# A change to a kernel

A Trainium2 kernel in raw Bass. Each change is traced through the code before it is run; then its result is given, and at the end why.

## The inputs

From the reference program:

~~~python
D_MODEL = 1024
BATCH = 1
SEQ = 1024
DEPTH = 1
D_MIX = D_MODEL
SB_HEAD_DIM = 64
D_SB = D_MIX // 2
SB_HEADS = D_SB // SB_HEAD_DIM
BLOCK_Q = 128
D_LRU = D_MIX // 4
LRU_BLOCKS = 4
LRU_BLOCK = D_LRU // LRU_BLOCKS
LRU_CONV_WIDTH = 4
LRU_C = 8.0
D_CONF = D_MIX // 4
CONF_CONV_WIDTH = 31
D_IN = 3 * D_SB + 2 * D_LRU + 2 * D_CONF
N_GROUPS = 4
EXPERTS_PER_GROUP = 8
N_EXPERTS = N_GROUPS * EXPERTS_PER_GROUP
TOP_K_FINE = 2
D_EXPERT = D_MODEL // 2
MOE_BLOCK = 256
EPS = 1e-6
DEPTH_2 = 2
GRID_W = 64
CTX_LEN = 256
DEEPNORM_ALPHA = (2 * DEPTH_2) ** 0.25
DEEPNORM_BETA = (8 * DEPTH_2) ** -0.25
LN_EPS = 1e-6
N_EVEN = (DEPTH_2 + 1) // 2
N_ODD = DEPTH_2 // 2
GLA_HEADS = 4
GLA_DK = 64
GLA_DV = 128
GLA_QK_W = GLA_HEADS * GLA_DK
GLA_V_W = GLA_HEADS * GLA_DV
GLA_GATE_RANK = 16
GLA_TAU = 16.0
GLA_CHUNK = 64
MLA_HEADS = 8
MLA_NOPE = 64
MLA_ROPE = 32
MLA_V = 64
MLA_Q_RANK = 256
MLA_KV_RANK = 128
MLA_V_W = MLA_HEADS * MLA_V
MLA_SCALE = (MLA_NOPE + MLA_ROPE) ** -0.5
def setup_inputs(seed=0):
    out = dict(first_inputs(seed))
    for name, value in second_inputs(seed + 1).items():
        if name != "x":
            out[name + "_2"] = value
    return out
def setup_inputs(seed=0):
    import zlib
    import numpy as np
    out = dict(_drawn_inputs(seed))
    spreads = {}
    factors = {'k_norm_g': 2.785,
     'lru_ba': 8.0,
     'lru_bx': 6.201,
     'conf_ln_b': 4.255,
     'conf_pw_b': 2.903,
     'ctx_2': 8.0,
     'c_ctx_2': 4.153,
     'ada_b_2': 5.148,
     'gla_b_2': 8.0,
     'gla_norm_g_2': 8.0,
     'mla_q_norm_g_2': 8.0,
     'mla_w_uq_2': 6.905,
     'mla_kv_norm_g_2': 8.0,
     'sgu_b_2': 4.841}
    for name, (base, spread) in spreads.items():
        noise = np.random.default_rng([zlib.crc32(name.encode()), seed]).standard_normal(out[name].shape)
        drawn = base * np.exp(spread * noise) if base else spread * noise
        out[name] = jnp.asarray(drawn.astype(out[name].dtype))
    for name, factor in factors.items():
        out[name] = (out[name] * factor).astype(out[name].dtype)
    return out
~~~

## The kernel

This version passes the check below. Parts that the changes do not touch are left out, as marked.

~~~python
from contextlib import ExitStack
import concourse.bass as bass
from concourse import mybir
F32 = mybir.dt.float32
F32R = mybir.dt.float32r
I32 = mybir.dt.int32
U32 = mybir.dt.uint32
ALU = mybir.AluOpType
ACT = mybir.ActivationFunctionType
AX = mybir.AxisListType.X
ADD, SUB, MUL, MAX, MIN = ALU.add, ALU.subtract, ALU.mult, ALU.max, ALU.min
EPS = 1e-6
# ... lines 13 to 15 left out
        self.sem, self.step, self.n, self.count = sem, step, 0, {}
    def up(self, *key):
        self.n += self.step
        assert not Signal.settled or self.count[key] == self.n, (self.sem, key)
        self.count[key] = self.n
        return self.sem, self.step
    def at(self, *key):
        return self.sem, self.count[key] if Signal.settled else self.count.get(key, 0)
class Later:
    def __init__(self, base, stage):
        self.base, self.stage = base, stage
    def up(self, *key):
        return self.base.up(self.stage, *key)
    def at(self, *key):
        return self.base.at(self.stage, *key)
# ... lines 31 to 42 left out
    def wait_ge(self, sem, value):
        if value > self.had.get(id(sem), 0):
            self.had[id(sem)] = value
            self.e.wait_ge(sem, value)
    def then(self, ins, sig, *key):
        ins.then_inc(*sig.up(*key))
        self.wait_ge(*sig.at(*key))
class Ring:
    def __init__(self, banks):
        self.banks, self.bank, self.before, self.empty = banks, {}, {}, {}
        self.start()
    def start(self):
        self.at, self.held = {}, {}
    def take(self, key, order):
        n = self.at.get(order, 0)
        self.at[order] = n + 1
# ... lines 59 to 61 left out
        self.before[key] = self.held.get(b)
        self.held[b] = key
        return self.banks[b]
    def ps(self, *key):
        return self.banks[self.bank[key]]
    def emptied(self, *key):
        return self.empty.get(self.before[key], [])
    def frees(self, key, *counts):
        self.empty[key] = list(counts)
# ... lines 71 to 73 left out
T = 1024
NT = 8
D = 1024
CAP = 128
NEXP = 32
NOV = 15
NBLK = NEXP + NOV
K4 = 256
DFT_SCALE = float((T * 128.0) ** -0.5)
def constants():
# ... lines 84 to 87 left out
    parts = {
        "ident": s == t, "ones": s + t >= 0, "bd64": same, "sltu": s < t, "glaf": same & (s <= t), "glar": same & (s >= t),
    }
    ang = np.arange(128) * 2.0 * np.pi / 128
    c2 = np.arange(128)[:, None] * np.arange(128)[None, :] % 128
    parts["perm"] = (s // 32 == t // 32) & (s % 32 == (t + 16) % 32)
# ... lines 94 to 100 stand in the diff
    n = np.arange(T)
    a = np.concatenate([(n // 64).astype(np.float32)[:, None] * inv, (n % 64).astype(np.float32)[:, None] * inv], 1)
    a = a.astype(np.float32)
    cos, sin = np.cos(a).T, np.sin(a).T
    rope_c = np.tile(np.concatenate([cos, cos]), (4, 1))
# ... lines 106 to 112 left out
    return {
        "k_small": np.ascontiguousarray(np.concatenate(flat, 1)),
        "k_rope": np.stack([rope_c, rope_s]).astype(np.float32),
        "k_dft": cn.astype(np.float32),
    }
def build(nc, A, out):
# ... lines 119 to 125 stand in the diff
    NC = at
    ctx = ExitStack()
    with ctx:
        MEM = ctx.enter_context(nc.sbuf_tensor("mem", [128, 401 * K4 // 2], F32))
        mem_at = nc.sbuf_base - 401 * K4 * 2
        CS = ctx.enter_context(nc.sbuf_tensor("cst", [128, NC - 256], F32))
        SM = ctx.enter_context(nc.sbuf_tensor("small", [128, 540], F32))
        PSM = ctx.enter_context(nc.psum_tensor("psm", [128, 8, 512], F32))
        PB = Ring([PSM[:, i, :] for i in range(8)])
        banks = PB.banks
        sigs = []
        def sig(name, step=1):
            sigs.append(Signal(ctx.enter_context(nc.semaphore(name)), step))
            return sigs[-1]
        def load(name):
            return sig(name, 16)
        def mem(kb, shape, p=128):
            n = 1
            for s in shape:
                n *= s
            o = round(kb * K4)
            ap = MEM[0:p, o:o + n]
            if len(shape) == 2:
                ap = ap.rearrange("p (a b) -> p a b", a=shape[0])
            if len(shape) == 3:
                ap = ap.rearrange("p (a b c) -> p a b c", a=shape[0], b=shape[1])
            return ap
        rounds = {}
        def rounded(kb, n):
# ... lines 155 to 158 left out
        def cst(name):
            o, n = constants_at[name]
            return CS[:, o:o + n]
        small_at = [0]
        def small(n):
            o = small_at[0]
            small_at[0] += n
            assert small_at[0] <= 540, small_at
            return SM[:, o:o + n]
        def mm(p, o, l, r, start, stop):
            return p.e.matmul(o, l, r, start=start, stop=stop, skip_group_check=True)
        def mm3(p, o, l, r, c, ls, rs, first, last):
            mm(p, o, l.hi[c][:, ls], r.hi[c][:, rs], first, False)
# ... lines 172 to 194 left out
        X = mem(0, [NT, D])
# ... lines 196 to 198 left out
        class Pieces:
            def __init__(self, name, pieces, loads):
# ... lines 201 to 203 left out
                slot = {}
# ... lines 205 to 209 left out
            def rows(self, kb, srcs, R, n):
# ... lines 211 to 231 left out
            def frees(self, i, count):
                self.free[i] = count
# ... lines 234 to 253 left out
        def piece(kb, src, col, n=256):
# ... lines 255 to 259 left out
        def proj3(p, key, w, col, src, t0, m=128, n=512):
# ... lines 261 to 275 left out
        class Turned:
# ... lines 277 to 337 left out
            def split_scalar(self, p):
                for q, c, m in self.blocks():
                    s_ = slice(512 * q, 512 * q + 128 * m)
# ... lines 341 to 355 left out
                p.e.tensor_scalar(src, src, self.scale[:, c:c + 1], self.shift[:, c:c + 1], MUL, ADD).then_inc(*self.dve.up("mod", q, c))
            def split_vector(self, p):
                p.wait_ge(*self.dve.at("norm", self.n // 2 * 2 - 1))
                for q, c, m in self.blocks():
                    s_ = slice(512 * q, 512 * q + 128 * m)
# ... lines 361 to 374 left out
        rows = mem(150, [256])
# ... lines 376 to 418 left out
            p.e.tensor_copy(ct, PB.ps("rows")[:, 0:94]).then_inc(*pro_dve.up("ct"))
# ... lines 420 to 448 left out
        in_pe, in_act, in_dve = sig("in_pe"), sig("in_act"), sig("in_dve")
# ... lines 450 to 694 left out
        AZ = (7,)
        def conf_tensor(p):
            for _ in range(62):
                yield
            for half in range(2):
                s0 = slice(512 * half, 512 * half + 512)
                cb = take(p, "cm", half, order=AZ)
# ... lines 702 to 707 left out
                cb = take(p, "cs", half, order=AZ)
# ... lines 709 to 715 left out
                for j in range(2):
                    cb = take(p, "cw", half, j, order=AZ)
# ... lines 718 to 792 left out
        def conf_pool(p):
            p.wait_ge(*pro_pe.at("rows"))
# ... lines 795 to 798 left out
        DV, DVD = mem(96, [NT, 512]), mem(TB, [NT, 512])
        STEP = rounded(162, 384)
        ITEMS = [(hp, qt) for hp in range(4) for qt in range(8)]
        N_AT = len(ITEMS)
        CHUNK = [(s, c) for s, (hp, qt) in enumerate(ITEMS) for c in range(1 + qt // 4)]
# ... lines 804 to 812 stand in the diff
        WL = [rounded(kb, 1024) for kb in (80, 84, 88, 92, 96, 100, 160, 164)]
# ... lines 814 to 823 stand in the diff
            p.wait_ge(*at_pe.at("t", N_AT - 1, 3))
            for i in range(NT):
                if i == 6:
                    p.wait_ge(*wo_dve.at(5))
                p.e.dma_start(X[:, i, :], xs[:, i, :]).then_inc(*x_in[i].up("again"))
        def steps_tensor(p):
            p.wait_ge(*at_act.at("step"))
# ... lines 831 to 856 left out
        def keys_tensor(p, s):
            hp, qt = ITEMS[s]
# ... lines 859 to 869 left out
        def turn_left_tensor(p, s):
            hp, qt = ITEMS[s]
# ... lines 872 to 881 left out
        def weighted_tensor(p, s):
            hp, qt = ITEMS[s]
# ... lines 884 to 890 left out
            for kb in range(2 * g + 2):
                parts = [(DV, 0, 256)] if kb < 2 * g else [(DVD, 0, 128), (DV, 128, 128)] if kb == 2 * g else [(DVD, 128, 128)]
# ... lines 893 to 898 left out
        def turn_left_copy(p, s):
            hp, qt = ITEMS[s]
# ... lines 901 to 934 left out
        def keep_scalar(p, s):
            hp, qt = ITEMS[s]
# ... lines 937 to 973 left out
        def left_vector(p, s):
            hp, qt = ITEMS[s]
            n = 128 * qt + 128
            p.wait_ge(*at_act.at("keep", CHUNK.index((s, qt // 4))))
            p.wait_ge(*at_pool.at("keep", s))
            for h in range(2):
                keep = KP[s % 3][:, h, 0:n][:, ::-1]
                p.e.tensor_tensor_scan(keep, keep, zero.broadcast_to([128, n]), 1.0, MUL, ADD).then_inc(*at_dve.up("left", s, h))
        def weighted_vector(p, s):
# ... lines 983 to 996 stand in the diff
                p.wait_ge(*at_act.at("keep", CHUNK.index((s, qt // 4))))
                p.e.affine_select(out=v, in_=v, compare_op=ALU.is_gt, fill=1.0, base=0, pattern=[[0, 2], [-1, 128]], channel_multiplier=1
                                  ).then_inc(*at_pool.up("keep", s))
# ... lines 1000 to 1067 left out
        def w_out_vector(p):
# ... lines 1069 to 1071 left out
            for i in range(NT):
                p.wait_ge(*x_in[i].at("again"))
                for q in range(2):
                    s_ = slice(512 * q, 512 * q + 512)
                    p.wait_ge(*wo_pe.at(i, q))
                    p.e.tensor_tensor(X[:, i, s_], PB.ps("wo", i, q), X[:, i, s_], ADD).then_inc(*wo_dve.up("x", i, q))
# ... lines 1078 to 1081 left out
                bn_row(p, n2_dve, i, X[:, i, :])
        ada_d = nc.dram_tensor("ada_d", [2, 2, 3072], F32).ap()
# ... lines 1084 to 1090 stand in the diff
        ada_pe, ada_act, ada_pool_ = sig("ada_pe"), sig("ada_act"), sig("ada_pool")
        def ada_pool(p):
# ... lines 1093 to 1102 left out
        def ada_fetch(p, i):
            g, k = i // 4, i % 4
            if i >= 5:
                p.wait_ge(*ada_pe.at(i - 5))
            if i == 5:
                p.wait_ge(*n2_pe.at("t", 0, 7))
# ... lines 1109 to 1127 left out
        def ada_tensor(p, i0, i1):
            for i in range(i0, i1):
                g, k = i // 4, i % 4
                ps = take_bank(p, 5 + g, "ada", g) if k == 0 else PB.ps("ada", g)
                if k == 0:
                    p.wait_ge(*ada_act.at("silu"))
                    p.wait_ge(*bias_in.at())
                    for j in range(4):
                        n = 4 * g + j
                        mm(p, ps[32 * j:32 * j + 32, :], cst("ident")[0:12, n:n + 1].broadcast_to([12, 32]), BIA, True, False)
                p.wait_ge(*ada_landed(i))
                for h in range(2):
                    for j in range(4):
                        last = mm(p, ps[32 * j:32 * j + 32, :], SCP[:, 2 * k + h, :], mem(ADA_AT[i][h], [2048])[:, 512 * j:512 * j + 512],
                                  False, k == 3 and h == 1)
                last.then_inc(*ada_pe.up(i))
        def ada_rows(p, g):
            p.wait_ge(*ada_pe.at(4 * g + 3))
            p.then(p.e.activation(ARW[g], PB.ps("ada", g), ACT.Copy), ada_act, "rows", g)
            PB.frees(("ada", g), ada_act.at("rows", g))
# ... lines 1148 to 1158 stand in the diff
        FEW = (0, 1, 2, 3, 4)
        wr_in, g2_in, h2_out, h2_rest_out = load("wr_in"), load("g2_in"), load("h2_out"), load("h2_rest_out")
        n2_pe, n2_act, n2_dve = sig("n2_pe"), sig("n2_act"), sig("n2_dve")
        def norm2_sync(p):
            p.wait_ge(*wo_pe.at(7, 1))
            p.e.dma_start(WR[:, :, 0:4], A["router_coarse"][0].rearrange("(p c) g -> p c g", c=8)).then_inc(*wr_in.up("c"))
# ... lines 1165 to 1172 stand in the diff
            p.wait_ge(*n2_act.at("rs"))
            p.wait_ge(*g2_in.at())
            for q in range(2):
                for j in range(4):
                    i = 4 * q + j
                    if i == 6:
                        p.wait_ge(*ada_pe.at(1))
                    p.e.scalar_tensor_tensor(H2[i], X[:, i, :], rs8[:, i:i + 1], G2R, MUL, MUL).then_inc(*n2_dve.up("h", i))
                for c in range(1, 8, 2):
                    p.wait_ge(*n2_pe.at("t", q, c))
                    p.e.tensor_copy(H2T[:, c, 512 * q:512 * q + 512], PB.ps("h2", q, c)).then_inc(*n2_dve.up("t", q, c))
                    PB.frees(("h2", q, c), n2_dve.at("t", q, c))
# ... lines 1185 to 1192 stand in the diff
                for j in range(4):
                    i = 4 * q + j
                    p.wait_ge(*n2_dve.at("h", i))
                    p.e.dma_start(h2d[128 * i:128 * i + 128, :], H2[i]).then_inc(*(h2_rest_out if q else h2_out).up(i))
                for c in range(0, 8, 2):
                    p.wait_ge(*n2_pe.at("t", q, c))
                    p.e.activation(H2T[:, c, 512 * q:512 * q + 512], PB.ps("h2", q, c), ACT.Copy).then_inc(*n2_act.up("t", q, c))
                    PB.frees(("h2", q, c), n2_act.at("t", q, c))
            p.wait_ge(*n2_pe.at("logits"))
# ... lines 1202 to 1204 left out
        def norm2_tensor(p):
            ada_tensor(p, 0, 2)
            for q in range(2):
                for c in range(8):
                    ps = take(p, "h2", q, c, order=FEW)
                    for j in range(4):
                        p.wait_ge(*n2_dve.at("h", 4 * q + j))
                        last = p.e.transpose(ps[:, 128 * j:128 * j + 128], H2[4 * q + j][:, c::8], cst("ident"))
                    last.then_inc(*n2_pe.up("t", q, c))
# ... lines 1214 to 1216 left out
            for c in range(8):
                for q in range(2):
                    p.wait_ge(*(n2_dve if c % 2 else n2_act).at("t", q, c))
                    last = mm(p, ps[64 * q:64 * q + 36, :], WR[:, c, :], H2T[:, c, 512 * q:512 * q + 512], c == 0, c == 7)
            last.then_inc(*n2_pe.up("logits"))
            p.wait_ge(*n2_act.at("logits"))
            for i in range(NT):
                q0 = 64 * (i // 4)
                ps = PB.ps("tokens", i // 4) if i % 4 else take(p, "tokens", i // 4, order=FEW)
# ... lines 1226 to 1232 stand in the diff
            for s in shape:
                n *= s
            ap = mem(rt_at[0], list(shape))
            rt_at[0] += n / 256
            return ap
        rt_pe, rt_act, rt_dve = sig("rt_pe"), sig("rt_act"), sig("rt_dve")
# ... lines 1239 to 1243 left out
        mc, ec, oc, sc, wg_ = tmp(8), tmp(8, 4), tmp(8, 4), tmp(8), tmp(8)
        mask, pen, LM = tmp(8, 32), tmp(8, 32), tmp(8, 32)
        m1, m2, o1, o2 = tmp(8), tmp(8), tmp(8, 32), tmp(8, 32)
        G1, G2 = small(8), small(8)
        e2, s2 = tmp(8), tmp(8)
# ... lines 1249 to 1263 stand in the diff
            p.then(p.e.tensor_tensor(o, o, iota, ADD), rt_dve, "at", *key)
            p.then(p.e.tensor_reduce(idx, o, AX, MIN), rt_dve, "first", *key)
            p.then(p.e.tensor_tensor(o, iota, bcast(idx, n), ALU.is_equal), rt_dve, "hot", *key)
        def router_vector(p):
            e = p.e
            p.wait_ge(*n2_pe.at("tokens"))
            for q in range(2):
                last = e.tensor_copy(L[:, 4 * q:4 * q + 4, :], PB.ps("tokens", q)[:, 0:144].rearrange("p (a b) -> p a b", a=4))
# ... lines 1272 to 1275 left out
            e.tensor_tensor(ec, LC, bcast(mc, 4), SUB).then_inc(*rt_dve.up("ec"))
            p.wait_ge(*rt_act.at("ec"))
# ... lines 1278 to 1302 left out
            p.wait_ge(*rt_pe.at("tot"))
# ... lines 1304 to 1312 left out
            p.then(e.tensor_tensor(BO, BO, cst("eidx"), SUB), rt_dve, "bo")
            p.wait_ge(*rt_pe.at("pos"))
# ... lines 1315 to 1317 left out
            p.then(e.tensor_tensor(OV, OV, BO.unsqueeze(1).broadcast_to([128, 8, 32]), MUL), rt_dve, "moved")
            p.then(e.tensor_tensor(PO, PO, OV, ADD), rt_dve, "slot")
            p.then(e.tensor_tensor(PO, PO, cst("eidx").unsqueeze(1).broadcast_to([128, 8, 32]), ADD), rt_dve, "place")
# ... lines 1321 to 1343 stand in the diff
            p.wait_ge(*rt_dve.at("d2"))
            p.e.activation(e2, e2, ACT.Exp).then_inc(*rt_act.up("e2"))
            for g in range(3):
                ada_rows(p, g)
        def router_tensor(p):
            ps = take(p, "pos", order=FEW)
            p.wait_ge(*rt_dve.at("oo"))
            mm(p, ps[:, 0:256], cst("sltu"), OO.rearrange("p a b -> p (a b)"), True, False)
            p.wait_ge(*rt_dve.at("pr", 7))
            mm(p, ps[:, 0:256], cst("ones"), PR.rearrange("p a b -> p (a b)"), False, True).then_inc(*rt_pe.up("pos"))
            ps = take(p, "tot", order=FEW)
            p.wait_ge(*rt_dve.at("tot"))
# ... lines 1356 to 1374 stand in the diff
        for e in range(NEXP):
            turns += [(e, UW), (e + 1, GW), (e, DW)]
        pieces, place = [], {}
        for e, (nm, c, n) in turns:
            if e < NEXP:
                for q in range(2):
                    r = slice(c // 2 * q, c // 2 * q + c // 2)
                    place[nm, e, q] = len(pieces)
# ... lines 1383 to 1389 stand in the diff
        HTB = [mem(56, [4, 128]), mem(58, [4, 128])]
        YBE = [mem(60, [1024]), mem(192, [1024])]
        XH = [[rounded(o + 2 * q, 512) for q in range(4)] for o in (40, 176)]
# ... lines 1393 to 1403 stand in the diff
        def gather(p, n):
# ... lines 1405 to 1424 stand in the diff
            for e in range(NEXP):
                product_tensor(p, e, 1, (lambda: turn_tensor(p, e + 1)) if e + 1 < NEXP else None)
                if e + 1 < NEXP:
# ... lines 1428 to 1431 left out
        def turn_tensor(p, n):
            k = n % 2
            p.wait_ge(*rows_in[k].at(n))
            for q in range(2):
# ... lines 1436 to 1438 left out
                last.then_inc(*moe_pe.up("x", n, q))
# ... lines 1440 to 1503 left out
        def product_scalar(p, n, v, middle):
# ... lines 1505 to 1508 left out
            if v == 0:
                p.wait_ge(*moe_pe.at("gu", n, 0, 1))
                if n >= 2:
                    p.wait_ge(*moe_dve.at("hd", n - 2))
                p.e.activation(SGB[n % 2], PB.ps("gu", n, 0), ACT.Silu).then_inc(*moe_act.up("silu", n))
                PB.frees(("gu", n, 0), moe_act.at("silu", n))
        def turn_hidden_scalar(p, n):
            p.wait_ge(*moe_pe.at("h", n))
            if n >= 2:
                p.wait_ge(*moe_pe.at("y", n - 2, 1, 1))
            p.e.activation(HH[n % 2][0], PB.ps("h", n), ACT.Copy).then_inc(*moe_act.up("h", n))
        def down_scalar(p, n):
            k = n % 2
            if n >= 2:
                p.wait_ge(*y_out[k].at(n - 2))
            for o in range(2):
# ... lines 1525 to 1532 stand in the diff
            product_vector(p, 0, 0, None)
            for e in range(NEXP):
                product_vector(p, e, 1, (lambda: turn_vector(p, e + 1)) if e + 1 < NEXP else None)
                if e + 1 < NEXP:
# ... lines 1537 to 1541 left out
        def turn_vector(p, n):
            for q in range(2):
                l = XH[n % 2][2 + q]
                p.wait_ge(*moe_act.at("x", n, q))
                if n >= 2:
                    p.wait_ge(*moe_pe.at("gu", n - 2, 1, 1))
                p.e.tensor_tensor(l, PB.ps("x", n, q), XH[n % 2][q].bitcast(F32), SUB).then_inc(*moe_dve.up("x", n, q))
                PB.frees(("x", n, q), moe_dve.at("x", n, q))
        def product_vector(p, n, v, middle):
# ... lines 1551 to 1554 left out
            if v == 1:
# ... lines 1556 to 1559 left out
                p.e.tensor_tensor(HDB[n % 2], PB.ps("gu", n, 1), SGB[n % 2], MUL).then_inc(*moe_dve.up("hd", n))
                PB.frees(("gu", n, 1), moe_dve.at("hd", n))
        def turn_hidden_vector(p, n):
            h, l = HH[n % 2]
            p.wait_ge(*moe_act.at("h", n))
            if n >= 2:
                p.wait_ge(*moe_pe.at("y", n - 2, 1, 1))
            p.e.tensor_tensor(l, PB.ps("h", n), h.bitcast(F32), SUB).then_inc(*moe_dve.up("h", n))
            PB.frees(("h", n), moe_dve.at("h", n))
        ov_pe, ov_act, ov_dve = sig("ov_pe"), sig("ov_act"), sig("ov_dve")
        ov_rows = [load("ov_rows0_in"), load("ov_rows1_in")]
        ov_w = [load("ov_gate_in"), load("ov_up_in"), load("ov_down_in")]
        ov_y = [load("ov_y0_out"), load("ov_y1_out")]
        past = sig("past_overflow")
        OVW = [mem(96, [8, 512]), mem(64, [8, 512]), mem(80, [4, 1024])]
        def overflow(p, name, body):
            p.wait_ge(*rt_dve.at("ei"))
            p.wait_ge(*moe_pe.at("y", NEXP - 1, 1, 1))
# ... lines 1578 to 1584 stand in the diff
                p.wait_ge(*ov_pe.at("y", NOV - 1, 1))
                for k in range(2):
                    p.wait_ge(*ov_y[k].at(NOV - 1 - (NOV - 1 - k) % 2))
# ... lines 1588 to 1599 left out
        def overflow_pool(p):
            for b in range(NOV):
                k = b % 2
# ... lines 1603 to 1610 stand in the diff
                p.wait_ge(*ov_rows[k].at(b))
                for q in range(2):
                    if b:
                        p.wait_ge(*ov_dve.at("x", b - 1, q))
# ... lines 1615 to 1617 left out
                for v in range(2):
                    p.wait_ge(*ov_w[v].at(b))
                    p.wait_ge(*ov_dve.at("x", b, 1))
                    if b:
                        p.wait_ge(*(ov_dve.at("hd", b - 1) if v else ov_act.at("silu", b - 1)))
# ... lines 1623 to 1625 left out
                p.wait_ge(*ov_dve.at("hd", b))
# ... lines 1627 to 1633 left out
                for q in range(2):
                    if b:
                        p.wait_ge(*(ov_act if q else ov_dve).at("y", b - 1))
# ... lines 1637 to 1639 left out
        def overflow_scalar(p):
            for b in range(NOV):
                k = b % 2
                p.wait_ge(*ov_pe.at("gu", b, 0))
                if b >= 2:
                    p.wait_ge(*ov_dve.at("hd", b - 2))
                p.e.activation(SGB[k], banks[2], ACT.Silu).then_inc(*ov_act.up("silu", b))
# ... lines 1647 to 1649 left out
                p.e.activation(HTB[k], banks[4].rearrange("p (a b) -> p a b", a=4), ACT.Copy).then_inc(*ov_act.up("h", b))
                p.wait_ge(*ov_pe.at("y", b, 1))
# ... lines 1652 to 1660 stand in the diff
                for q in range(2):
                    p.wait_ge(*ov_pe.at("x", b, q))
                    if b >= 2:
                        p.wait_ge(*ov_pe.at("gu", b - 2, 1))
                    p.e.tensor_copy(XTB[k][:, 4 * q:4 * q + 4, :], banks[q].rearrange("p (a b) -> p a b", a=4)
                                    ).then_inc(*ov_dve.up("x", b, q))
                p.wait_ge(*ov_pe.at("gu", b, 1))
                p.wait_ge(*ov_act.at("silu", b))
                if b >= 2:
                    p.wait_ge(*ov_pe.at("h", b - 2))
                p.e.tensor_tensor(HDB[k], banks[3], SGB[k], MUL).then_inc(*ov_dve.up("hd", b))
                p.wait_ge(*ov_pe.at("y", b, 0))
# ... lines 1673 to 1698 stand in the diff
                p.e.dma_start(x2d[i], X[:, i, :]).then_inc(*x2_out.up(i))
        gbc, gnc, qnc, kvc = small(4), small(1), small(2), small(1)
        cols_in, mods_in = load("cols2_in"), load("mods_in")
        SH, SCL = {}, {}
        for key in ("l0", "c0", "l1"):
# ... lines 1704 to 1721 left out
        def mods_pool(p):
# ... lines 1723 to 1728 left out
            for key, l, r in (("l0", 0, 0), ("c0", 0, 1), ("l1", 1, 0)):
                p.e.dma_start(SH[key], ada_d[l, r, 0:1024].rearrange("(p c) -> p c", c=8)).then_inc(*mods_in.up(key, 0))
# ... lines 1731 to 1736 stand in the diff
        def even_norms_vector(p):
# ... lines 1738 to 1770 left out
        for n_, key in enumerate(plain):
# ... lines 1772 to 1820 left out
        def even_tensor(p, norms):
# ... lines 1822 to 1835 left out
            none = iter(())
# ... lines 1837 to 1849 left out
        def even_elementwise(p, who, split, norms):
# ... lines 1851 to 1871 left out
            none = iter(())
# ... lines 1873 to 2450 left out
            p.then(p.e.tensor_reduce(NM[:, h:h + 1], scored(s), AX, MAX), ml_dve, "top", s)
# ... lines 2452 to 2465 left out
        class Post:
# ... lines 2467 to 2527 left out
            def vector(self, p):
                self.before(p)
                p.wait_ge(*self.rows_in[0].at())
                for i in range(NT):
                    p.wait_ge(*self.arrived(i))
                    for q in range(2):
                        s_ = slice(512 * q, 512 * q + 512)
# ... lines 2535 to 2797 left out
        def out_sync(p):
            for i in range(NT):
                p.wait_ge(*post1.pool.at("x", i))
                p.e.dma_start(od[:, i, :], X[:, i, :]).then_inc(*out_done.up(i))
            p.wait_ge(*out_done.at(7))
            p.wait_ge(*x2_out.at(7))
# ... lines 2804 to 2812 stand in the diff
        def sync(e):
# ... lines 2814 to 2827 left out
        def tensor(e):
# ... lines 2829 to 2833 left out
            attention_tensor(p, conf)
# ... lines 2835 to 2840 stand in the diff
            even_norms_tensor(p)
# ... lines 2842 to 2893 left out
        def gpsimd(e):
            p = On(e)
# ... lines 2896 to 2905 stand in the diff
        Signal.settled = False
# ... lines 2907 to 2912 left out
        block = ctx.enter_context(nc.Block())
# ... lines 2914 to 2934 left out
~~~

## The check

Each version is built for the chip and then run in the instruction-level simulator with its race detector on. The run must end, and the outputs must be finite and agree with the reference within bounds. A version can fail by a data race, a semaphore race, a deadlock, NaN or inf, wrong values, a read of memory that it has not written, or a refusal by the build. The simulator fills memory that was never written with NaN and refuses most reads of bytes that still belong to an earlier tile.

## Change 1, to the kernel above

~~~diff
--- before.py
+++ after.py
@@ -94,7 +94,9 @@
     u = np.arange(256)[None, :]
     parts["step"] = 1.0 * (s == u - 1) - 1.0 * (s == u)
     parts["iota"] = t + 0.0 * s
-    parts["tok"] = s + 128.0 * np.arange(8)[None, :]
+    token = s + 128.0 * np.arange(8)[None, :]
+    parts["tok"] = np.repeat(token + 1.0, 2, axis=1)
+    parts["row"] = np.repeat(2.0 * token + 1.0, 2, axis=1) + np.arange(16)[None, :] % 2
     parts["eidx"] = 128.0 * t[:, :32] + 0.0 * s
     parts["dftc"] = np.concatenate([np.cos(ang)[c2], np.sin(ang)[c2]], 1)
     inv = np.float32(10000.0) ** (-np.arange(8, dtype=np.float32) / 8)
@@ -119,7 +121,7 @@
     constants_at = {}
     at = 0
     for name, n in (("ident", 128), ("ones", 128), ("bd64", 128),
-                    ("sltu", 128), ("glaf", 128), ("glar", 128), ("perm", 128), ("step", 256), ("iota", 128), ("tok", 8), ("eidx", 32),
+                    ("sltu", 128), ("glaf", 128), ("glar", 128), ("perm", 128), ("step", 256), ("iota", 128), ("tok", 16), ("row", 16), ("eidx", 32),
                     ("dftc", 256)):
         constants_at[name] = (at, n)
         at += n
@@ -804,9 +806,7 @@
         TURNS = [(s, b) for s, (hp, qt) in enumerate(ITEMS) for b in range(1 + qt // 2)]
         at_pe, at_act, at_dve, at_pool = sig("at_pe"), sig("at_act"), sig("at_dve"), sig("at_pool")
         zero = small(1)
-        zrow = mem(44, [512])
-        ysl = nc.dram_tensor("ysl", [NBLK * 128, D], F32).ap()
-        ysl_zero, wo_in = load("ysl_zero"), [load("wo0_in"), load("wo1_in")]
+        wo_in = [load("wo0_in"), load("wo1_in")]
         w_o = A["w_out"][0].rearrange("(j p) n -> p j n", p=128)
         WO = [mem(kb, [1024]) for kb in (80, 84, 88, 92, 24, 28, 160, 164)]
         WH = [rounded(kb, 1024) for kb in (112, 128, 116, 132, 120, 136, 124, 140)]
@@ -814,10 +814,6 @@
         WO_HI = {12: 0, 14: 1, 20: 2, 22: 3, 27: 4, 29: 5}
         wo_act, wo_dve, wo_pe = [Later(x, "wo") for x in (at_act, at_dve, at_pe)]
         def attention_sync(p):
-            p.wait_ge(*at_pool.at("zrow"))
-            for b in range(NEXP, NBLK):
-                p.e.dma_start(ysl[128 * b:128 * b + 128, :].rearrange("p (q n) -> p q n", q=2),
-                              zrow.unsqueeze(1).broadcast_to([128, 2, 512])).then_inc(*ysl_zero.up(b))
             p.wait_ge(*at_pe.at("last", 7))
             for j in range(8):
                 p.e.dma_start(WO[j], w_o[:, j, :]).then_inc(*wo_in[j // 4].up(j))
@@ -983,14 +979,10 @@
             hp, qt = ITEMS[s]
             g, G = qt // 2, s // 2
             p.wait_ge(*at_pe.at("pv", G))
-            if hp == 3:
-                p.wait_ge(*ysl_zero.at(NBLK - 1))
             p.e.tensor_copy(YT[:, hp, 256 * g:256 * g + 256], PB.ps("pv", G)[:, 0:256]).then_inc(*at_dve.up("y", G))
             PB.frees(("pv", G), at_dve.at("y", G))
         def attention_pool(p):
             conf_pool(p)
-            p.wait_ge(*in_pe.at("v", 7))
-            p.e.memset(zrow, 0.0).then_inc(*at_pool.up("zrow"))
             for s in range(N_AT):
                 hp, qt = ITEMS[s]
                 v = KP[s % 3][:, :, 128 * qt:128 * qt + 128]
@@ -1084,7 +1076,7 @@
         cnd = small(16)
         SCP = mem(192.5, [8, 32])
         BIA = mem(62, [512], p=12)
-        ARW = [mem(49 + 2 * g, [512]) for g in range(3)]
+        ARW = [mem(kb, [512]) for kb in (32, 51.5, 53.5)]
         ADA_AT = [(144, 152), (184.5, 104), (64, 72), (80, 88), (160, 168), (112, 120), (184.5, 176), (64, 72), (80, 88), (160, 168), (112, 120),
                   (184.5, 176)]
         cond_in, bias_in, ada_out = load("cond_in"), load("ada_bias_in"), load("ada_out")
@@ -1148,11 +1140,10 @@
             for j in range(4):
                 n = 4 * g + j
                 p.e.dma_start(ada_d[n // 6, :, 512 * (n % 6):512 * (n % 6) + 512], ARW[g][32 * j:32 * j + 2, :]).then_inc(*ada_out.up(n))
-        h2d = nc.dram_tensor("h2d", [T + 1, D], F32).ap()
-        std = nc.dram_tensor("std", [NBLK * 128, 1], I32).ap()
+        h2d = nc.dram_tensor("h2d", [T, D], F32).ap()
+        y2d = nc.dram_tensor("y2d", [2 * T, D], F32).ap()
         H2T = mem(128, [8, T])
         WR = mem(33, [8, 36])
-        zr = mem(56, [1024], p=1)
         G2R = mem(196, [1024])
         H2 = [mem(kb, [D]) for kb in (112, 116, 120, 124, 96, 100, 104, 108)]
         LT = mem(60, [512])
@@ -1165,8 +1156,6 @@
             p.e.dma_start(WR[:, :, 4:36], A["router_fine"][0].rearrange("(p c) g -> p c g", c=8)).then_inc(*wr_in.up("all"))
             p.e.dma_start(BIA, A["ada_b_2"].rearrange("l (h n) -> (l h) n", n=512)).then_inc(*bias_in.up())
         def norm2_vector(p):
-            p.wait_ge(*wo_pe.at(7, 1))
-            p.e.memset(zr, 0.0).then_inc(*n2_dve.up("zr"))
             p.wait_ge(*n2_dve.at("mv", 7))
             p.then(p.e.tensor_tensor(sq8, mvv[:, :, 0], mvv[:, :, 0], MUL), n2_dve, "sq")
             p.e.tensor_tensor(sq8, sq8, mvv[:, :, 1], ADD).then_inc(*n2_dve.up("ms"))
@@ -1185,8 +1174,6 @@
         def norm2_scalar(p):
             ada_silu(p)
             p.e.preload_act_table_set(LN_EXP)
-            p.wait_ge(*n2_dve.at("zr"))
-            p.e.dma_start(h2d[T:T + 1, :], zr).then_inc(*h2_out.up("pad"))
             p.wait_ge(*n2_dve.at("ms"))
             rsqrt(p, rs8, sq8, 1, n2_act, "rs").then_inc(*n2_act.up("rs"))
             for q in range(2):
@@ -1226,7 +1213,7 @@
                 last = p.e.transpose(ps[:, 36 * (i % 4):36 * (i % 4) + 36], LT[q0:q0 + 36, 128 * (i % 4):128 * (i % 4) + 128],
                                      cst("ident")[q0:q0 + 36, q0:q0 + 36])
             last.then_inc(*n2_pe.up("tokens"))
-            ada_tensor(p, 4, 12)
+            ada_tensor(p, 4, 9)
         rt_at = [34.5]
         def tmp(*shape):
             n = 1
@@ -1249,15 +1236,12 @@
         OO, PR, TOT = tmp(8, 32), tmp(8, 32), tmp(32)
         NV, NVI, CN, ON, BO = tmp(32), tmp(32), tmp(32), tmp(32), tmp(32)
         PO, OV, PS_ = tmp(8, 32), tmp(8, 32), tmp(8, 2)
-        POSI = small(16).bitcast(I32).rearrange("p (a b) -> p a b", a=8)
-        TOKI = small(8).bitcast(I32)
         EB, EF = tmp(15, 32), tmp(16)
         EI = small(16).bitcast(I32)
-        INI = mem(60, [128], p=NBLK).bitcast(I32)
-        STI = mem(60.5, [128], p=NBLK).bitcast(I32)
-        STF = mem(61, [128], p=NBLK)
-        TAB = small(NBLK).bitcast(I32)
-        std_init, std_set, std_in = load("std_init"), load("std_set"), load("std_in")
+        SLOT, BLK, RH, SL = tmp(16), tmp(16), mem(56, [16, 2 * NBLK]), mem(34.5, [16, 128])
+        PAD = tmp(2 * NBLK)
+        TABS = small(2 * NBLK).bitcast(I32)
+        TAB, TROW = TABS[:, 0:NBLK], TABS[:, NBLK:2 * NBLK]
         def onehot(p, o, i, v, n, iota, idx, *key):
             p.then(p.e.tensor_tensor(o, i, bcast(v, n), ALU.is_equal), rt_dve, "eq", *key)
             p.then(p.e.tensor_scalar(o, o, -64.0, 64.0, MUL, ADD), rt_dve, "far", *key)
@@ -1321,23 +1305,35 @@
             for k, o in enumerate((o1, o2)):
                 p.then(e.tensor_tensor(OV, PO, o, MUL), rt_dve, "of", k)
                 p.then(e.tensor_reduce(PS_[:, :, k], OV, AX, ADD), rt_dve, "pos", k)
-            e.tensor_copy(POSI, PS_).then_inc(*rt_dve.up("posi"))
-            e.tensor_copy(TOKI, cst("tok")).then_inc(*rt_dve.up("toki"))
+            place_ = PS_.rearrange("p a b -> p (a b)")
+            p.then(e.tensor_scalar(SLOT, place_, 128.0, None, ALU.mod), rt_dve, "slot in block")
+            p.then(e.tensor_tensor(BLK, place_, SLOT, SUB), rt_dve, "block start")
+            p.then(e.tensor_scalar(BLK, BLK, 1.0 / 128, None, MUL), rt_dve, "block")
+            p.then(e.tensor_tensor(RH[:, :, 0:NBLK], cst("iota")[:, 0:NBLK].unsqueeze(1).broadcast_to([128, 16, NBLK]),
+                                   BLK.unsqueeze(2).broadcast_to([128, 16, NBLK]), ALU.is_equal), rt_dve, "in block")
+            p.then(e.tensor_tensor(RH[:, :, NBLK:2 * NBLK], RH[:, :, 0:NBLK], cst("row").unsqueeze(2).broadcast_to([128, 16, NBLK]), MUL),
+                   rt_dve, "row in block")
+            e.tensor_tensor(RH[:, :, 0:NBLK], RH[:, :, 0:NBLK], cst("tok").unsqueeze(2).broadcast_to([128, 16, NBLK]), MUL
+                            ).then_inc(*rt_dve.up("token in block"))
+            for i in range(4):
+                s_ = slice(4 * i, 4 * i + 4)
+                e.tensor_tensor(SL[:, s_, :], cst("iota").unsqueeze(1).broadcast_to([128, 4, 128]),
+                                SLOT[:, s_].unsqueeze(2).broadcast_to([128, 4, 128]), ALU.is_equal).then_inc(*rt_dve.up("in slot", i))
             io15 = cst("iota")[:, 0:15].unsqueeze(2).broadcast_to([128, 15, 32])
             p.then(e.tensor_tensor(EB, NVI.unsqueeze(1).broadcast_to([128, 15, 32]), io15, ALU.is_le), rt_dve, "eb")
             p.then(e.tensor_reduce(EF[:, 0:15], EB, AX, ADD), rt_dve, "ef")
             p.then(e.tensor_scalar(EF[:, 0:15], EF[:, 0:15], 31.0, None, MIN), rt_dve, "ef31")
             p.then(e.tensor_copy(EF[:, 15:16], NVI[:, 31:32]), rt_dve, "en")
             e.tensor_copy(EI, EF).then_inc(*rt_dve.up("ei"))
-            e.memset(INI, T).then_inc(*rt_dve.up("ini"))
         def table_vector(p):
+            p.wait_ge(*rt_pe.at("tab"))
+            ps = PB.ps("tab")[:, 0:2 * NBLK]
+            p.then(p.e.tensor_scalar(PAD, ps, 0.0, 8192.0, ALU.is_equal, MUL), rt_dve, "pad")
+            p.then(p.e.scalar_tensor_tensor(PAD, ps, -1.0, PAD, ADD, ADD), rt_dve, "rows")
+            PB.frees(("tab",), rt_dve.at("rows"))
+            p.e.tensor_copy(TABS, PAD).then_inc(*rt_dve.up("tab"))
             for i in range(3):
                 WE.split_vector(p, i)
-            p.wait_ge(*std_in.at())
-            p.e.tensor_copy(STF, STI).then_inc(*rt_dve.up("stf"))
-            p.wait_ge(*rt_pe.at("tab"))
-            p.e.tensor_copy(TAB, PB.ps("tab")[:, 0:NBLK]).then_inc(*rt_dve.up("tab"))
-            PB.frees(("tab",), rt_dve.at("tab"))
         def router_scalar(p):
             p.wait_ge(*rt_dve.at("ec"))
             p.e.activation(ec, ec, ACT.Exp).then_inc(*rt_act.up("ec"))
@@ -1356,19 +1352,16 @@
             mm(p, ps[:, 0:32], cst("ones"), TOT, True, True).then_inc(*rt_pe.up("tot"))
         def table_tensor(p):
             ps = take(p, "tab", order=FEW)
-            p.wait_ge(*rt_dve.at("stf"))
-            p.e.transpose(ps[:, 0:NBLK], STF, cst("ident")[0:NBLK, 0:NBLK]).then_inc(*rt_pe.up("tab"))
-        def router_pool(p):
-            p.wait_ge(*rt_dve.at("ini"))
-            p.e.dma_start(std[:, :].rearrange("(b s) o -> b (s o)", s=128), INI).then_inc(*std_init.up())
-            p.wait_ge(*rt_dve.at("toki"))
-            p.wait_ge(*std_init.at())
-            for i in range(NT):
-                for k in range(2):
-                    p.e.indirect_dma_start(out=std[:, :], out_offset=bass.IndirectOffsetOnAxis(ap=POSI[:, i, k:k + 1].bitcast(U32), axis=0),
-                                           in_=TOKI[:, i:i + 1], in_offset=None).then_inc(*std_set.up(i, k))
-            p.wait_ge(*std_set.at(7, 1))
-            p.e.dma_start(STI, std[:, :].rearrange("(b s) o -> b (s o)", s=128)).then_inc(*std_in.up())
+            for i in range(16):
+                p.wait_ge(*rt_dve.at("token in block"))
+                p.wait_ge(*rt_dve.at("in slot", i // 4))
+                last = mm(p, ps[:, 0:2 * NBLK], SL[:, i, :], RH[:, i, :], i == 0, i == 15)
+            last.then_inc(*rt_pe.up("tab"))
+        def rows_pool(p):
+            p.wait_ge(*n2_dve.at("h", 7))
+            p.e.memset(XGB[0], 0.0).then_inc(*moe_pool.up(0))
+            p.wait_ge(*ada_pe.at(11))
+            p.e.memset(XGB[1], 0.0).then_inc(*moe_pool.up(1))
         RING = [96, 64, 80, 112, 128, 144, 160]
         GW, UW, DW = ("exp_w_gate", 8, 512), ("exp_w_up", 8, 512), ("exp_w_down", 4, 1024)
         turns = [(0, GW)]
@@ -1383,7 +1376,7 @@
                     pieces.append((RING[len(pieces) % len(RING)], [(A[nm][0, e].rearrange("(p c) n -> p c n", c=c)[:, r, :], 0, n)],
                                    c // 2, n))
         WE = Pieces("experts", pieces, slot_in)
-        XGB = [mem(32, [1024]), mem(36, [1024])]
+        XGB = [mem(196, [1024]), mem(188, [1024])]
         XTB = [mem(40, [8, 128]), mem(44, [8, 128])]
         SGB = [mem(48, [512]), mem(50, [512])]
         HDB = [mem(52, [512]), mem(54, [512])]
@@ -1393,11 +1386,11 @@
         HH = [[rounded(o + 2 * q, 512) for q in range(2)] for o in (56, 184)]
         rows_in = [load("rows0_in"), load("rows1_in")]
         y_out = [load("y0_out"), load("y1_out")]
-        moe_pe, moe_act, moe_dve = sig("moe_pe"), sig("moe_act"), sig("moe_dve")
+        moe_pe, moe_act, moe_dve, moe_pool = sig("moe_pe"), sig("moe_act"), sig("moe_dve"), sig("moe_pool")
         def cols(parts, n):
             return [x[:, 128 * c:128 * c + 128] for x in parts for c in range(n)]
         def experts_sync(p):
-            first = {0: [n2_pe.at("t", 1, 7), h2_rest_out.at(7), ysl_zero.at(NBLK - 1)], 1: [ada_pe.at(7)], 2: [ada_pe.at(8)],
+            first = {0: [n2_pe.at("t", 1, 7), h2_rest_out.at(7)], 1: [ada_pe.at(7)], 2: [ada_pe.at(8)],
                      3: [ada_pe.at(10)], 4: [n2_pe.at("logits")], 5: [n2_pe.at("logits")], 6: [ada_pe.at(9)]}
             for i in range(len(pieces)):
                 WE.fetch(p, i, *first.get(i, []))
@@ -1405,20 +1398,28 @@
             k = n % 2
             if n >= 2:
                 p.wait_ge(*moe_pe.at("x", n - 2, 1))
+            p.wait_ge(*moe_pool.at(k))
             p.e.indirect_dma_start(out=XGB[k], out_offset=None, in_=h2d,
-                                   in_offset=bass.IndirectOffsetOnAxis(ap=TAB[:, n:n + 1].bitcast(U32), axis=0)
-                                   ).then_inc(*rows_in[k].up(n))
+                                   in_offset=bass.IndirectOffsetOnAxis(ap=TAB[:, n:n + 1].bitcast(U32), axis=0),
+                                   bounds_check=T - 1, oob_is_err=False).then_inc(*rows_in[k].up(n))
+        def scatter(p, n):
+            k = n % 2
+            p.wait_ge(*moe_act.at("y", n, 1))
+            p.e.indirect_dma_start(out=y2d, out_offset=bass.IndirectOffsetOnAxis(ap=TROW[:, n:n + 1].bitcast(U32), axis=0),
+                                   in_=YBE[k], in_offset=None, bounds_check=2 * T - 1, oob_is_err=False).then_inc(*y_out[k].up(n))
         def experts_pool(p):
             p.wait_ge(*rt_dve.at("tab"))
             p.wait_ge(*h2_out.at(3))
             p.wait_ge(*h2_rest_out.at(7))
-            p.wait_ge(*rt_act.at("e2"))
             gather(p, 0)
             gather(p, 1)
             mods_pool(p)
             for e in range(2, NEXP):
                 p.wait_ge(*moe_dve.at("hd", e - 2))
                 gather(p, e)
+                scatter(p, e - 2)
+            for e in range(NEXP - 2, NEXP):
+                scatter(p, e)
         def experts_tensor(p):
             turn_tensor(p, 0)
             product_tensor(p, 0, 0, None)
@@ -1525,8 +1526,6 @@
                 p.wait_ge(*moe_pe.at("y", n, 1, o))
                 p.e.activation(YBE[k][:, 512 * o:512 * o + 512], PB.ps("y", n, o), ACT.Copy).then_inc(*moe_act.up("y", n, o))
                 PB.frees(("y", n, o), moe_act.at("y", n, o))
-            p.wait_ge(*moe_act.at("y", n, 1))
-            p.e.dma_start(ysl[128 * n:128 * n + 128, :], YBE[k]).then_inc(*y_out[k].up(n))
         def experts_vector(p):
             p.wait_ge(*ada_out.at(11))
             turn_vector(p, 0)
@@ -1578,7 +1577,6 @@
             p.wait_ge(*moe_act.at("y", NEXP - 1, 1))
             for k in range(2):
                 p.wait_ge(*y_out[k].at(NEXP - 2 + k))
-            p.wait_ge(*ysl_zero.at(NBLK - 1))
             had = dict(p.had)
             with p.e.If(p.e.value_load(EI[0:1, 15:16], min_val=0, max_val=15) > 0):
                 body(p)
@@ -1603,8 +1601,17 @@
                 if b >= 2:
                     p.wait_ge(*ov_pe.at("x", b - 2, 1))
                 p.e.indirect_dma_start(out=XGB[k], out_offset=None, in_=h2d,
-                                       in_offset=bass.IndirectOffsetOnAxis(ap=TAB[:, NEXP + b:NEXP + b + 1].bitcast(U32), axis=0)
-                                       ).then_inc(*ov_rows[k].up(b))
+                                       in_offset=bass.IndirectOffsetOnAxis(ap=TAB[:, NEXP + b:NEXP + b + 1].bitcast(U32), axis=0),
+                                       bounds_check=T - 1, oob_is_err=False).then_inc(*ov_rows[k].up(b))
+                if b:
+                    overflow_scatter(p, b - 1)
+            overflow_scatter(p, NOV - 1)
+        def overflow_scatter(p, b):
+            k = b % 2
+            p.wait_ge(*ov_act.at("y", b))
+            p.wait_ge(*ov_dve.at("y", b))
+            p.e.indirect_dma_start(out=y2d, out_offset=bass.IndirectOffsetOnAxis(ap=TROW[:, NEXP + b:NEXP + b + 1].bitcast(U32), axis=0),
+                                   in_=YBE[k], in_offset=None, bounds_check=2 * T - 1, oob_is_err=False).then_inc(*ov_y[k].up(b))
         def overflow_tensor(p):
             for b in range(NOV):
                 k = b % 2
@@ -1652,9 +1659,6 @@
                 if b >= 2:
                     p.wait_ge(*ov_y[k].at(b - 2))
                 p.e.activation(YBE[k][:, 512:1024], banks[6], ACT.Copy).then_inc(*ov_act.up("y", b))
-                p.wait_ge(*ov_act.at("y", b))
-                p.wait_ge(*ov_dve.at("y", b))
-                p.e.dma_start(ysl[128 * (NEXP + b):128 * (NEXP + b) + 128, :], YBE[k]).then_inc(*ov_y[k].up(b))
         def overflow_vector(p):
             for b in range(NOV):
                 k = b % 2
@@ -1673,26 +1677,22 @@
                 if b >= 2:
                     p.wait_ge(*ov_y[k].at(b - 2))
                 p.e.tensor_copy(YBE[k][:, 0:512], banks[5]).then_inc(*ov_dve.up("y", b))
-        CB = [mem(32 + 4 * i, [1024]) for i in range(8)]
-        cb_in = [load(f"cb{i}_in") for i in range(8)]
+        CB = [mem(32 + 8 * i, [2, 1024]) for i in range(4)]
+        cb_in = [load(f"cb{i}_in") for i in range(4)]
         x2d = nc.dram_tensor("x2d", [NT, 128, D], F32).ap()
         x2_out, cb_dve = load("x2_out"), sig("cb_dve")
-        def combine_pool(p):
-            p.wait_ge(*rt_dve.at("posi"))
-            for k in range(16):
-                i, q = k // 2, k % 2
-                if k >= 8:
-                    p.wait_ge(*cb_dve.at(k - 8))
-                p.e.indirect_dma_start(out=CB[k % 8], out_offset=None, in_=ysl,
-                                       in_offset=bass.IndirectOffsetOnAxis(ap=POSI[:, i, q:q + 1].bitcast(U32), axis=0)
-                                       ).then_inc(*cb_in[k % 8].up(k))
+        def combine_sync(p):
+            for i in range(NT):
+                if i >= 4:
+                    p.wait_ge(*cb_dve.at(2 * i - 7))
+                p.e.dma_start(CB[i % 4], y2d[256 * i:256 * i + 256, :].rearrange("(p k) d -> p k d", k=2)).then_inc(*cb_in[i % 4].up(i))
         def combine_vector(p):
             for k in range(16):
                 i, q = k // 2, k % 2
                 if q:
                     p.wait_ge(*cb_dve.at(k - 1))
-                p.wait_ge(*cb_in[k % 8].at(k))
-                p.e.scalar_tensor_tensor(X[:, i, :], CB[k % 8], (G1, G2)[q][:, i:i + 1], X[:, i, :], MUL, ADD).then_inc(*cb_dve.up(k))
+                p.wait_ge(*cb_in[i % 4].at(i))
+                p.e.scalar_tensor_tensor(X[:, i, :], CB[i % 4][:, q, :], (G1, G2)[q][:, i:i + 1], X[:, i, :], MUL, ADD).then_inc(*cb_dve.up(k))
         def combine_scalar(p):
             for i in range(NT):
                 p.wait_ge(*cb_dve.at(2 * i + 1))
@@ -1731,6 +1731,7 @@
                 p.e.dma_start(SCL[key], ada_d[l, r, 1024:2048].rearrange("(p c) -> p c", c=8)).then_inc(*mods_in.up(key, 1))
         def even_sync(p):
             p.e.dma_start(CXR, A["ctx_2"][0].rearrange("(t p) d -> p t d", p=128)).then_inc(*ctx_in.up())
+            combine_sync(p)
             first = {0: [nC.all_there()], 3: []}
             for i in range(len(WV.pieces)):
                 WV.fetch(p, i, *first.get(i, []))
@@ -2804,9 +2805,6 @@
             p.wait_ge(*x3_out.at(7))
             p.wait_ge(*h2_out.at(3))
             p.wait_ge(*h2_rest_out.at(7))
-            p.wait_ge(*ysl_zero.at(NBLK - 1))
-            p.wait_ge(*std_init.at())
-            p.wait_ge(*std_set.at(7, 1))
             p.wait_ge(*ada_out.at(11))
             for k in range(2):
                 p.wait_ge(*y_out[k].at(NEXP - 2 + k))
@@ -2835,6 +2833,7 @@
             w_out_tensor(p)
             norm2_tensor(p)
             router_tensor(p)
+            ada_tensor(p, 9, 12)
             table_tensor(p)
             experts_tensor(p)
             overflow(p, "tensor", overflow_tensor)
@@ -2896,10 +2895,9 @@
             prologue_pool(p)
             attention_pool(p)
             ada_pool(p)
-            router_pool(p)
+            rows_pool(p)
             experts_pool(p)
             overflow(p, "gpsimd", overflow_pool)
-            combine_pool(p)
             up_pool_copies(p)
             post0.pool_rows(p)
             post1.pool_rows(p)
~~~

### Trace

1. Hunks in order.
   - Constants: `tok` becomes 16 wide (token+1), new `row` is 16 wide.
   - Attention: `zrow`, `ysl`, `ysl_zero` and their waits go.
   - `ARW` moves to 32, 51.5 and 53.5.
   - `h2d` loses its pad row, `y2d` [2T, D] appears, and `zr` and its DMA go.
   - `ada_tensor` is split 4..8 and 9..11.
   - Router: `SLOT`, `BLK`, `RH` (56), `SL` (34.5), `PAD`, `TABS`; the table comes from 16 matmuls into bank "tab".
   - `rows_pool` zeroes `XGB`, moved to 196 and 188.
   - Gathers and scatters gain bounds checks; the scatters run on GpSimd.
   - Combine loads `CB` from the sync queue in four 8 KiB buffers.

2. SBUF total in bytes. MEM is 401·128·4 = 205312. CS holds 7·128+256+128+16+16+32 = 1344 floats = 5376. SM is 2160. The sum is 212848, against 208 KiB = 212992 in the Trainium skill's SBUF page, leaving 144 bytes. It fits by those printed allocations. `small` use changes from 16+8+16+47 = 87 to 16+94 = 110, up 23; the other uses that count toward 540 are not all printed, so the assertion cannot be evaluated.

3. Table values. For slot index 2i+k, `tok` is 128i+p+1 and `row` is 2(128i+p)+1+k. `place_` 300 gives SLOT 44 and BLK 256/128 = 2. `RH` column 2 holds token+1, column 49 holds row+1. `SL[:, i, :]` is one-hot at 44, so output partition 44 receives the values. An unused slot sums to 0; `PAD` becomes 8192, then 0-1+8192 = 8191. That exceeds T-1 and 2T-1, so it is skipped with `oob_is_err=False`. A used one becomes token and 2·token+k. Largest 2048 is exact in fp32. The sixteen matmuls start at i == 0 and stop at 15, one group of 94 columns in one bank.

4. Operands. `tensor_scalar` and `scalar_tensor_tensor` each take one PSUM input, within the PSUM rule. `PAD` is SBUF fp32. `TABS` is an int32 copy of exact integers. Chained DVE steps use `p.then`, which waits on completion. The final `RH` multiply waits through "row in block" before it overwrites columns 0..46, and PE waits "token in block" and each "in slot" quarter.

5. Does `SL` destroy live router data? It spans 34.5..42.5, the first 2048 floats of the `tmp` area. Known buffers preceding NVI total 88+768+528+16+512+32+32 = 1976 floats; with L of 288, if it is allocated there, NVI begins at 2264 or later, beyond `SL`. Lines 1239 to 1243 are left out, so the L placement is not certain. `o1` and `o2` are last read under "of", waited. OO and PR are PE operands, and `p.wait_ge(*rt_pe.at("pos"))` precedes. The gates from `e2` must be formed before this tail because the printed tail and `table_vector` contain no such step.

6. `RH` is 16·94 = 1504 floats, 5.875 KiB: 56..61.875. It overlays LT at 60..62, whose last PE read ends at "tokens", waited by `router_vector`. BIA begins at 62. `ARW[1]` and `ARW[2]` end at 55.5. `ARW[0]` covers 32..34 over WR at 33; `ada_rows` starts after "d2", which follows the logits. `SGB[1]` (50..52) crosses `ARW[1]`, but silu 1 needs expert inputs split after DVE's `p.wait_ge(*ada_out.at(11))`.

7. Removed wo wait: could H2 overwrite WH still being read? `n2_dve.at("mv", 7)` follows `w_out_vector`, which waits `wo_pe.at(i, q)` through (7, 1). That closes it. The removed zrow chain leaves attention sync with `at_pe.at("last", 7)`, and Pool still waits on "keep" before selecting.

8. `XGB[0]` at 196..200 replaces G2R: memset waits `n2_dve.at("h", 7)`, its last read. `XGB[1]` at 188..192 lies in the ADA area 184.5..192.5: memset waits `ada_pe.at(11)`. During experts, XH[1] is 176..184, HH[1] 184..188, YBE[1] 192..196; the ring ends at 176. Gather 0 waits moe_pool 1, gather 1 waits 2. Skipped rows therefore hold zero or earlier finite rows, never NaN.

9. Deadlock through the split? PE runs i = 9..11 after router_tensor. Their weight fetch waits reach only ada_pe(6). ACT does e2 before `ada_rows`, so DVE can finish "pr" and "tot" first. Pool waits ada_pe(11), which PE reaches without Pool's tables. Sync's pieces waiting ada 9 and 10 follow; the weight splits now come after "tab", so the table no longer sits behind them. No cycle appears.

10. Pool loop. e=2: hd 0, gather 2 (needs x 0), scatter 0 (needs y 0). y 0 needs at most gather 1 or 2, already issued. e=31: gather 31, scatter 29; then scatters 30 and 31. ACT reuses YBE at n after y_out n-2, issued in Pool trip e=n, which needs only y n-2. One scatter per semaphore is outstanding. The overflow has the same form, gather b then scatter b-1, then scatter 14, waiting both ACT and DVE halves.

11. Combine. `y2d[256*i...]` with (p k) gives row 2(128i+p)+k, matching `row`; q selects G1 or G2. Every token's two rows are scattered once, so no row remains unwritten. CB i=4 waits cb_dve(1), and i=7 waits cb_dve(7), the last readers of their slots. Does sync wait for the scatters? `overflow` waits both `y_out` counts and, in the branch, both `ov_y` counts; the sync calls are left out. CXR at the head of `even_sync` was issued in the same place with no local wait, which fits a preceding overflow but does not prove it.

12. `combine_pool` removal takes Pool's cb_dve waits ahead of `up_pool_copies`; its targets are left out. `h2_out.at(3)` remains the first half's count without "pad".

13. No printed fault is found. The riskiest new access is the combine read of `y2d` on sync, closed by the `y_out` and `ov_y` waits in `overflow` if sync calls it; after it come the small-buffer total and the 144 spare bytes. The forecast is a pass.

Verdict before the run: it passes the check (chance of passing: 74 in 100).

### Result

The version was refused by the build.

~~~text
AssertionError: ran out of SBUF while allocating tensor small (dt.float32[128, 540]); need 2160B, have 2144B (base=227200, top=229344)
  line 2930, in kernel: build(nc, aps, out)
  line 134, in build: SM = ctx.enter_context(nc.sbuf_tensor("small", [128, 540], F32))
~~~

## Trying a fix

The build asks 2160 bytes for `small` and has 2144: it is 16 short. `mem` takes 205312 and the widened `cst` 5376, so base 227200 puts their start at 16512, and the top is 229344. Step 2's 212992 bytes thus overstate the room by 160, turning 144 spare into minus 16. The change set this off by widening `tok` from 8 to 16 and adding `row`: 24 floats, 96 bytes. `small(2 * NBLK)` also raises the slice total by 23, which the assertion may refuse next. A repair must cut the allocation without starving its slices. Both tables fit `MEM` at 34.125, between WR's end and the router area at 34.5; the former `XGB[0]` owned those bytes throughout the experts. Small use then falls 71 below the passing version's, at most 469, so 512 suffices.

~~~diff
--- before.py
+++ after.py
@@ -132,5 +132,5 @@
         mem_at = nc.sbuf_base - 401 * K4 * 2
         CS = ctx.enter_context(nc.sbuf_tensor("cst", [128, NC - 256], F32))
-        SM = ctx.enter_context(nc.sbuf_tensor("small", [128, 540], F32))
+        SM = ctx.enter_context(nc.sbuf_tensor("small", [128, 512], F32))
         PSM = ctx.enter_context(nc.psum_tensor("psm", [128, 8, 512], F32))
         PB = Ring([PSM[:, i, :] for i in range(8)])
@@ -166,5 +166,5 @@
             o = small_at[0]
             small_at[0] += n
-            assert small_at[0] <= 540, small_at
+            assert small_at[0] <= 512, small_at
             return SM[:, o:o + n]
         def mm(p, o, l, r, start, stop):
@@ -1241,5 +1241,5 @@
         SLOT, BLK, RH, SL = tmp(16), tmp(16), mem(56, [16, 2 * NBLK]), mem(34.5, [16, 128])
         PAD = tmp(2 * NBLK)
-        TABS = small(2 * NBLK).bitcast(I32)
+        TABS = mem(34.125, [2 * NBLK]).bitcast(I32)
         TAB, TROW = TABS[:, 0:NBLK], TABS[:, NBLK:2 * NBLK]
         def onehot(p, o, i, v, n, iota, idx, *key):
~~~

`small` now needs 2048 bytes of 2144, and its tighter assertion still holds at 469 or less. The 94 table floats span 8736 to 8830, below `SL` at 8832 and above `ARW[0]` and WR. `CB[0]` overwrites them only in the combine, likely after the scatter waits in `overflow`. A left-out tenant of those bytes is unlikely. The larger risk is the rest of the change, none of which has run: overlays, bounds-checked DMAs and the split waits. Chance of passing: 77 in 100.

The patched version was refused by the build.

~~~text
DOES NOT COMPILE: (TensorScalarPtr: I-16132)Source Kernel "kernel:"File "kernel.py",line 1309 [INTERNAL_ERROR] [NCC_IXCG864] ISA check failed
 6# 0x0000561AA92F759B in bin/walrus_driver
[cut]
~~~

### A second try, on top of the first

The first fault is gone: the allocations fit and the code generator is reached, where a second fault that it hid now shows. The message, cut at its end, names a TensorScalarPtr at line 1309 and error NCC_IXCG864, a failed ISA check. Counted from the hunk header, line 1309 is the `tensor_scalar` with `ALU.mod` that forms `SLOT`. Its operands are plain fp32 tiles, as in neighbouring accepted forms, so the likely offender is the operation. Nothing else printed uses it. A repair must split places 0 to 6015 by 128 exactly. Subtracting 127/256 from place/128 leaves every value within 127/256 of its block; adding and removing 12582912, where fp32 spacing is 1, rounds it. `SLOT` is then place minus 128 times block.

~~~diff
--- before.py
+++ after.py
@@ -1307,7 +1307,8 @@
                 p.then(e.tensor_reduce(PS_[:, :, k], OV, AX, ADD), rt_dve, "pos", k)
             place_ = PS_.rearrange("p a b -> p (a b)")
-            p.then(e.tensor_scalar(SLOT, place_, 128.0, None, ALU.mod), rt_dve, "slot in block")
-            p.then(e.tensor_tensor(BLK, place_, SLOT, SUB), rt_dve, "block start")
-            p.then(e.tensor_scalar(BLK, BLK, 1.0 / 128, None, MUL), rt_dve, "block")
+            p.then(e.tensor_scalar(BLK, place_, 1.0 / 128, -127.0 / 256, MUL, ADD), rt_dve, "block near")
+            p.then(e.tensor_scalar(BLK, BLK, 12582912.0, None, ADD), rt_dve, "block raised")
+            p.then(e.tensor_scalar(BLK, BLK, -12582912.0, None, ADD), rt_dve, "block")
+            p.then(e.scalar_tensor_tensor(SLOT, BLK, -128.0, place_, MUL, ADD), rt_dve, "slot in block")
             p.then(e.tensor_tensor(RH[:, :, 0:NBLK], cst("iota")[:, 0:NBLK].unsqueeze(1).broadcast_to([128, 16, NBLK]),
                                    BLK.unsqueeze(2).broadcast_to([128, 16, NBLK]), ALU.is_equal), rt_dve, "in block")
~~~

Only multiply and add remain, in forms the kernel already uses. For place 300, 2.34375 less 0.49609375 is 1.84765625, which rounds to 2, and the slot is 44; place 0 gives -0.49609375, which rounds to 0. Separate instructions store each fp32 sum, and `p.then` orders them. One more count on `rt_dve` is harmless, since `up` assigns it by key. The risk left is that the table, scatters and overlays have still not run in the simulator. Chance of passing: 77 in 100.

The patched version passed the check.

The build now accepts the version and the check passes: the smaller `small` tensor and the moved tables fit, and the kernel runs without `ALU.mod`. The patch cures both faults for the check; it was not run on a chip. The price is one more Vector instruction. The two patched runs differ only in the `mod` replacement. How full `small` is, any other tenant of the tables' new bytes and the sync calls around the combine stay unprinted, so for these the first patch rests on left-out lines and the passing run. That `mod` itself offended was called likely, which the run supports.

## Why change 1 failed

The deciding rule for space comes from the allocator: a tensor must end by the builder's own top. Before the change the three tensors took 212752 bytes, 80 fewer than the room, and that slack protected them.

A second fault lay behind it. The ISA check refused the instruction at line 1309, the `tensor_scalar` with `ALU.mod`; that the operation offended, and not an operand, is inferred. The run bears this out: the `mod` line and the two that formed the block from it gave way to multiplies and adds, and the build went through. The version before the change needed no split by 128, since it scattered through the whole places in `POSI`.

On a chip. The build refuses this version, so no program exists and nothing reaches a chip.

The trace in hindsight. Step 2 went wrong: "The sum is 212848, against 208 KiB = 212992 in the Trainium skill's SBUF page, leaving 144 bytes." The sum is right, but the limit was taken as exact, though that page gives about 208 KiB. Only the old total was known to fit, and the change adds 96 bytes to it. `mem_at = nc.sbuf_base - 401 * K4 * 2` shows that the builder has its own base, which the step never brought in.

Step 13 named "the 144 spare bytes" as a risk, yet ranked it behind the combine read and still forecast a pass. Its "No printed fault is found" was false as well: the `ALU.mod` line is printed, and the build refuses it. The growth of 23 floats inside `small` was recounted correctly, but it takes no extra allocation; `CS` does.

Step 3 worked the example of place 300 through the remainder, and step 4 checked operands, dtypes and waits. Neither asked whether the Vector engine's instruction accepts `ALU.mod`, an operation that no other printed line uses. The patched version removes it.

To carry over. When a change enlarges any allocated tensor in a kernel whose SBUF is nearly full, add up the tensors before and after: only the old total is known to fit, and the ≈208 KiB figure cannot vouch for the last few hundred bytes. Treat an ALU operation that no accepted line uses as unproven, however right its arithmetic.
